# A change to a kernel

A Trainium2 kernel in raw Bass. Each change is traced through the code before it is run; then its result is given, and at the end why.

## The inputs

From the reference program:

~~~python
D_MODEL = 1024
BATCH = 1
SEQ = 512
DEPTH = 2
DEC_BATCH = 1
DEC_SEQ = 32
PAST_LEN = 256
CHUNK = 64
D_MIX = D_MODEL
D_POOL = D_MIX // 4
POOL_WINDOWS = (2, 4, 8, 16)
POOL_GROUP = D_POOL // len(POOL_WINDOWS)
POOL_HIST = max(POOL_WINDOWS) - 1
D_CONF = (D_MIX - D_POOL) // 2
CONF_WIDTH = 31
D_SC = D_MIX - D_POOL - D_CONF
SC_WIDTH = 3
D_IN = D_POOL + 2 * D_CONF + 3 * D_SC
PEER_HEADS = 8
PEER_NKEYS = 128
PEER_EXPERTS = PEER_NKEYS * PEER_NKEYS
PEER_TOPK = 16
PEER_DKEY = 128
PEER_DHALF = PEER_DKEY // 2
PEER_BLOCK = 128
EPS = 1e-6
kernel_name = 'hybrid_pool_conformer_shortconv_peer_step'
_drawn_inputs = setup_inputs
def setup_inputs(seed: int = 0) -> dict:
    key = jax.random.key(seed)
    ks = jax.random.split(key, 24)
    def nrm(k, shape, scale):
        return jax.random.normal(k, shape, jnp.float32) * scale
    return {
        'x_prompt': nrm(ks[0], (BATCH, SEQ, D_MODEL), 1.0),
        'x_sample': nrm(ks[1], (DEC_BATCH, DEC_SEQ, D_MODEL), 1.0),
        'state_pool': nrm(ks[2], (DEPTH, DEC_BATCH, POOL_HIST, D_POOL), 1.0),
        'state_dwconv': nrm(ks[3], (DEPTH, DEC_BATCH, CONF_WIDTH - 1, D_CONF), 0.5),
        'state_shortconv': nrm(ks[4], (DEPTH, DEC_BATCH, SC_WIDTH - 1, D_SC), 1.0),
        'g_mix': 1.0 + nrm(ks[5], (DEPTH, D_MODEL), 0.02),
        'w_in': nrm(ks[6], (DEPTH, D_MODEL, D_IN), D_MODEL ** -0.5),
        'w_pool': nrm(ks[7], (DEPTH, len(POOL_WINDOWS), POOL_GROUP, POOL_GROUP), POOL_GROUP ** -0.5),
        'pool_scale': 1.0 + nrm(ks[8], (DEPTH, D_POOL), 0.02),
        'w_dw': nrm(ks[9], (DEPTH, CONF_WIDTH, D_CONF), CONF_WIDTH ** -0.5),
        'b_dw': nrm(ks[10], (DEPTH, D_CONF), 0.02),
        'ln_g': 1.0 + nrm(ks[11], (DEPTH, D_CONF), 0.02),
        'ln_b': nrm(ks[12], (DEPTH, D_CONF), 0.02),
        'w_sc': nrm(ks[13], (DEPTH, SC_WIDTH, D_SC), SC_WIDTH ** -0.5),
        'w_out': nrm(ks[14], (DEPTH, D_MIX, D_MODEL), D_MIX ** -0.5),
        'g_ffn': 1.0 + nrm(ks[15], (DEPTH, D_MODEL), 0.02),
        'w_q': nrm(ks[16], (DEPTH, D_MODEL, PEER_HEADS * PEER_DKEY), D_MODEL ** -0.5),
        'sub_keys': nrm(ks[17], (DEPTH, PEER_HEADS, 2, PEER_NKEYS, PEER_DHALF), PEER_DHALF ** -0.5),
        'expert_u': nrm(ks[18], (DEPTH, PEER_EXPERTS, D_MODEL), D_MODEL ** -0.5),
        'expert_v': nrm(ks[19], (DEPTH, PEER_EXPERTS, D_MODEL), PEER_HEADS ** -0.5),
        'g_final': 1.0 + nrm(ks[20], (D_MODEL,), 0.02),
    }
def setup_inputs(seed=0):
    import zlib
    import numpy as np
    out = dict(_drawn_inputs(seed))
    spreads = {}
    factors = {'ln_b': 2.804, 'g_final': 2.953}
    for name, (base, spread) in spreads.items():
        noise = np.random.default_rng([zlib.crc32(name.encode()), seed]).standard_normal(out[name].shape)
        drawn = base * np.exp(spread * noise) if base else spread * noise
        out[name] = __import__('jax').numpy.asarray(drawn.astype(out[name].dtype))
    for name, factor in factors.items():
        out[name] = (out[name] * factor).astype(out[name].dtype)
    return out
~~~

## The kernel

This version passes the check below. Parts that the changes do not touch are left out, as marked.

~~~python
import math
from contextlib import ExitStack
import concourse.bass as bass
from concourse import mybir
ALU = mybir.AluOpType
ACT = mybir.ActivationFunctionType
AX = mybir.AxisListType
F32 = mybir.dt.float32
U32 = mybir.dt.uint32
I32 = mybir.dt.int32
P = 128
RING = 10
GROUP = 8
TICKS = 42
EPS = 1e-6
LOWEST = -3.0e38
NORM, NORM_ROWS, TURN_X, HT_SET, PROJ_A, PROJ_B, GATE_SIGMOID, HISTORY, GLU = 0, 1, 2, 3, 4, 6, 6, 6, 7
CONV, PROJ_C, POOLING, SH_COPY, POOL_MIX, POOL_KEEP, SHORT, MEAN, CENTRE = 8, 8, 9, 9, 10, 11, 12, 12, 13
OUT_A, OUT_B, SQUARE, VAR, SCALE, SILU, REPEAT, OUT_C, STATES, X1 = 13, 14, 14, 15, 16, 17, 18, 18, 19, 19
STD2, NORM2, TURN_X1, HT2_SET, QUERY, SCORES, ROUTE, FINISH, LOAD_X = 20, 21, 22, 23, 24, 26, 27, 39, 24
TURN_H = 40
CONV_TICKS = 4
ORDER = [(0, 0), (0, 1), (0, 2), (0, 3), (0, 4), (1, 0), (1, 1), (1, 4), (1, 2), (1, 3)]
U_WEIGHT = [0, 5, 5, 6, 7, 7, 7, 7, 1, 1, 1, 1, 2] + [5] * 11 + [7, 7, 0, 0] + [0] * 14
V_WEIGHT = [4, 3, 3, 2, 3, 3, 3, 3, 6, 7, 7, 7, 6] + [2] * 11 + [3, 3, 3, 5] + [5] * 11 + [3, 3, 3]
U_END = [8, 26, 26, 26, 8, 26, 26, 8, 26, 26]
GELU, WEIGH, TURN = 0, 1, 2
V_PLAN = {0: [(11, 42, 0, 0, 92)], 1: [(0, 25, 0, 92, 128), (29, 42, 1, 0, 56)],
# ... lines 29 to 34 left out
X_PLAN = [("sum", 0, (1, 10), (1, 27)), ("sum", 1, (2, 10), (2, 27)), ("sum", 2, (3, 10), (3, 36)),
# ... lines 36 to 39 left out
SWITCH, SWITCH_W_IN, SWITCH_W_OUT, SWITCH_W_Q = 3, 9, 19, 27
def build(nc, A, O):
    DEPTH, D = A["g_mix"].shape
    SEQ, LS = A["x_prompt"].shape[1], A["x_sample"].shape[1]
    DP, DC, DSC = A["state_pool"].shape[3], A["state_dwconv"].shape[3], A["state_shortconv"].shape[3]
    HP, HC, HS = A["state_pool"].shape[2], A["state_dwconv"].shape[2], A["state_shortconv"].shape[2]
    NE = A["expert_u"].shape[1]
    HEADS, NK, DH = A["sub_keys"].shape[1], A["sub_keys"].shape[3], A["sub_keys"].shape[4]
    TOPK = 16
    KPICK = HEADS * TOPK
    DC8 = D // P
    CP, CC, CS = DP // P, DC // P, DSC // P
    D_IN = DP + 2 * DC + 3 * DSC
    WINDOWS = (2, 4, 8, 16)
    TILES = SEQ // P + 1
    ITEMS = len(ORDER)
    COPIES = P // LS
    SPICK = KPICK // COPIES
    HALVES = 2 * GROUP
    assert (CP, CC, CS, DC8, KPICK, NK, DH, COPIES, SPICK) == (2, 3, 3, 8, 128, 128, 64, 4, 32)
    assert sorted(ORDER) == [(l, k) for l in range(DEPTH) for k in range(TILES)]
    def layer(m):
        return ORDER[m][0]
    def is_sample(m):
        return ORDER[m][1] == TILES - 1
    def first_tile(m):
        return ORDER[m][1] == 0
    def width(m):
        return LS if is_sample(m) else P
    def loads(m):
        return COPIES if is_sample(m) else 1
    def outputs_state(m):
        return ORDER[m][1] >= TILES - 2
    def state_count(m):
        return sum(outputs_state(i) for i in range(m + 1))
    def samples(m):
        return sum(is_sample(i) for i in range(m + 1))
    def above(m):
        return ORDER.index((layer(m) - 1, ORDER[m][1]))
    def share(weight, t0, t1, lo, hi, tick):
        if not t0 <= tick < t1:
            return range(0)
        whole = sum(weight[t0:t1])
        return range(*(lo + math.floor((hi - lo) * sum(weight[t0:t]) / whole + 1e-9) for t in (tick, tick + 1)))
    def picks(n):
        return SPICK if is_sample(n) else KPICK
    def u_at(n, tick):
        return [("u", n, r) for r in share(U_WEIGHT, 0, U_END[n], 0, picks(n), tick)] if 0 <= n < ITEMS else []
    def v_at(n, tick):
        return [("v", v, i) for t0, t1, v, lo, hi in V_PLAN.get(n, ()) for i in share(V_WEIGHT, t0, t1, lo, hi, tick)]
    def merged(some, others):
        both = [((i + 0.5) / len(part), p, key) for p, part in enumerate((some, others)) for i, key in enumerate(part)]
        return [key for _, _, key in sorted(both)]
    FETCHES = [key for n in range(ITEMS + 1) for tick in range(TICKS) for key in merged(u_at(n, tick), v_at(n, tick))]
    AT = {key: i for i, key in enumerate(FETCHES)}
    assert len(AT) == sum(picks(v) + width(v) for v in range(ITEMS))
    def landed(engine, key):
        engine.wait_ge(s_row[AT[key] % RING], 16 * (AT[key] // RING + 1))
    def done(engine, key):
        engine.wait_ge(s_free[AT[key] % RING], AT[key] // RING + 1)
    def last_u(n):
        return "u", n, picks(n) - 1
    def last_v(v):
        return "v", v, width(v) - 1
    def place(v, i):
        return (0, i) if is_sample(v) else (i % 4, i // 4)
    GROUPS = [(v, g) for v in range(ITEMS) for g in range(width(v) // GROUP)]
    def groups_at(n, tick):
        after = v_at(n, tick + 1) if tick + 1 < TICKS else v_at(n + 1, 0)
        return [(v, i // GROUP) for _, v, i in after if i % GROUP == 0]
    assert [g for n in range(ITEMS + 1) for tick in range(TICKS) for g in groups_at(n, tick)] == GROUPS
    def ended(n, tick, ago):
        return [n] if n < ITEMS and tick == U_END[n] + ago else []
    def loads_at(n, tick):
        return [(i, v) for i, (_, v, at, _) in enumerate(X_PLAN) if at == (n, tick)]
    def sums_at(n, tick):
        return [(i, v) for i, (what, v, _, at) in enumerate(X_PLAN) if at == (n, tick) and what != "norm"]
    def norms_at(n, tick):
        return [(i, v) for i, (what, v, _, at) in enumerate(X_PLAN) if at == (n, tick) and what != "sum"]
    SUMS = [v for what, v, _, _ in X_PLAN if what != "norm"]
    NORMS = [v for what, v, _, _ in X_PLAN if what != "sum"]
    assert SUMS == list(range(ITEMS))
    def stored(v):
        return 16 * (X_PLAN.index(next(x for x in X_PLAN if x[0] == "sum" and x[1] == v)) + 1)
    eu = A["expert_u"].rearrange("l e d -> (l e) d")
    ev = A["expert_v"].rearrange("l e d -> (l e) d")
    with ExitStack() as ctx:
        def sb(name, shape, dt=F32):
            return ctx.enter_context(nc.sbuf_tensor(name, shape, dt))
        def ps(name):
            return ctx.enter_context(nc.psum_tensor(name, [P, 1024], F32))
        def sem(name):
            return ctx.enter_context(nc.semaphore(name))
# ... lines 133 to 137 left out
        xb = sb("x_mix", [P, D])
        x_out = sb("x_out", [P, D])
        hT = sb("hT", [P, DC8, P])
        yT = sb("yT", [P, DC8, P])
        qT = yT
        work = sb("work", [P, 2048])
        zbuf = sb("zbuf", [P, CC, HC + P])
        ubuf = sb("ubuf", [P, CP, HP + P])
        mbuf = sb("mbuf", [P, CS, HS + P])
        strip = sb("strip", [P, (HALVES + 1) * LS])
        coefT = sb("coefT", [P, 2, P])
        ids = sb("ids", [P, 2, KPICK], U32)
        idsT = sb("idsT", [P, 3, P], U32)
        gates = sb("gates", [P, KPICK])
        dots = sb("dots", [P, KPICK])
        coef = sb("coef", [P, KPICK])
        idf = sb("idf", [P, KPICK])
        best = sb("best", [P, KPICK])
        ident = sb("ident", [P, P])
        ones = sb("ones", [P, P])
        iota_i = sb("iota_i", [P, TOPK], I32)
        iota_f = sb("iota_f", [P, TOPK])
        w_pool = sb("w_pool_sb", [P, DEPTH, CP, P])
        chan = sb("chan", [P, DEPTH, CC, HC + 1 + 3 + HS + 1])
        gain = sb("gain", [P, DEPTH, 2 * DC8 + CP])
        stat = sb("stat", [P, 16])
# ... lines 164 to 166 left out
        x_mid = nc.dram_tensor("x_mid", [SEQ + LS, D], F32).ap()
        keys_1 = nc.dram_tensor("keys_1", [P, HEADS * NK], F32).ap()
        NCH = HC + 1 + 3 + HS + 1
        TAP, BIAS, LNG, LNB, STAP = 0, HC + 1, HC + 2, HC + 3, HC + 4
        xn = work[:, 0:1024]
        upper = work[:, 1024:2048]
        zc = work[:, 0:384].rearrange("p (c t) -> p c t", c=CC)
        sig = work[:, 384:768].rearrange("p (c t) -> p c t", c=CC)
        lnstd = work[:, 384:512]
        win_a = work[:, 768:768 + CP * (HP + P)].rearrange("p (c t) -> p c t", c=CP)
        win_b = work[:, 1056:1056 + CP * (HP + P)].rearrange("p (c t) -> p c t", c=CP)
        pdif = work[:, 1344:1600].rearrange("p (c t) -> p c t", c=CP)
        shc = work[:, 1600:1984].rearrange("p (c t) -> p c t", c=CS)
        cand = work[:, 0:512].rearrange("p (h a b) -> p h a b", h=2, a=TOPK)
        left = work[:, 512:1024]
        onehot = [work[:, o:o + 512].rearrange("p (h s m) -> p h s m", h=2, s=TOPK) for o in (0, 512)]
        tv = work[:, 1408:1472].rearrange("p (h q k) -> p h q k", h=2, q=2)
        ti = work[:, 1472:1536].bitcast(U32).rearrange("p (h q k) -> p h q k", h=2, q=2)
        tif = work[:, 1536:1600].rearrange("p (h q k) -> p h q k", h=2, q=2)
        bj = work[:, 1600:1632].bitcast(U32).rearrange("p (h k) -> p h k", h=2)
        ab = work[:, 1632:1696].bitcast(U32).rearrange("p (q h k) -> p q h k", q=2, h=2)
        abf = work[:, 1696:1760].rearrange("p (q h k) -> p q h k", q=2, h=2)
        ij = work[:, 1760:1824].rearrange("p (q h k) -> p q h k", q=2, h=2)
        laid = strip[:, LS - 1:LS - 1 + HALVES * LS].rearrange("p (s o) -> p s o", o=LS)[:, :, 0]
        psA, psB, psH, acc = ps("psA"), ps("psB"), ps("psH"), ps("acc")
        def tri(ap):
            return ap.rearrange("p (c t) -> p c t", t=P)
# ... lines 194 to 197 left out
        p_ya = tri(psB[:, 512:768])
        TAPS = HC // CONV_TICKS + 1
        def taps_of(tick):
            return range(TAPS * (tick - CONV), min(TAPS * (tick - CONV + 1), HC + 1))
        STATE_CHUNKS = [(ubuf, c, HP) for c in range(CP)] + [(zbuf, c, HC) for c in range(CC)] + \
# ... lines 203 to 209 left out
        s_wpz = sem("w_pool_cleared")
        s_wp = sem("w_pool_loaded")
# ... lines 212 to 221 left out
        s_pB = sem("second_projection_made")
        s_pC = sem("third_projection_made")
# ... lines 224 to 234 left out
        s_hT = sem("hT_set")
# ... lines 236 to 243 left out
        s_xhat = sem("ln_normed")
        s_pd = sem("pool_diff")
        s_ya = sem("pool_mixed")
        s_sh = sem("s_h_copied")
        s_yp = sem("yT_pool_set")
        s_yb = sem("yT_conf_set")
        s_yc = sem("yT_short_set")
        s_yr = sem("yT_conf_repeated")
        s_nst = sem("new_states_turned")
        s_nsc = sem("new_states_copied")
        s_nso = sem("new_states_stored")
# ... lines 255 to 261 left out
        s_h = sem("h_turned_back")
        s_qT = sem("queries_copied")
        s_sc = sem("first_scores_made")
# ... lines 265 to 274 left out
        s_cturn = sem("coefficients_turned")
# ... lines 276 to 282 left out
        dve_step = sem("dve_step")
        act_step = sem("act_step")
        block = ctx.enter_context(nc.Block())
        def rows_of(m):
            k = ORDER[m][1]
            return slice(k * P, k * P + width(m))
        def x_source(m):
            if layer(m):
                return x_mid[rows_of(m), :]
            if is_sample(m):
                return A["x_sample"][0, :, :]
            return A["x_prompt"][0, m * P:(m + 1) * P, :]
        def x_loads(m):
            return 16 * sum(loads(i) for i in range(m + 1))
        def final_column(v):
            return 4 + 2 * (5, 6, 7, 8, 9).index(v)
        @block.sync
        def _(sp):
            def load_params():
                for l in range(DEPTH):
                    taps = rows[0:NCH, 0, l * DC:(l + 1) * DC]
                    sp.dma_start(taps[TAP:TAP + HC + 1, :], A["w_dw"][l]).then_inc(s_prm, 16)
                    sp.dma_start(taps[BIAS:BIAS + 1, :], A["b_dw"][l:l + 1, :]).then_inc(s_prm, 16)
                    sp.dma_start(taps[LNG:LNG + 1, :], A["ln_g"][l:l + 1, :]).then_inc(s_prm, 16)
                    sp.dma_start(taps[LNB:LNB + 1, :], A["ln_b"][l:l + 1, :]).then_inc(s_prm, 16)
                    sp.dma_start(taps[STAP:NCH, :], A["w_sc"][l]).then_inc(s_prm, 16)
                    for name, r, n in (("g_mix", 0, DC8), ("g_ffn", DC8, DC8), ("pool_scale", 2 * DC8, CP)):
                        sp.dma_start(rows[r:r + n, 1, l * P:(l + 1) * P],
                                     A[name][l].rearrange("(c p) -> c p", p=P)).then_inc(s_prm, 16)
            def load_w_in(l):
                for j in range(4):
                    sp.dma_start(w_in[:, 2 * j:2 * j + 2, :],
                                 A["w_in"][l, 2 * j * P:(2 * j + 2) * P, :].rearrange("(c p) n -> p c n", p=P))\
                        .then_inc(s_win[j], 16)
            def load_w_out(l):
                sp.dma_start(w_out[:, :, :], A["w_out"][l].rearrange("(c p) n -> p c n", p=P)).then_inc(s_wout, 16)
            def load_w_q(l):
                sp.dma_start(w_q[:, :, :], A["w_q"][l].rearrange("(c p) n -> p c n", p=P)).then_inc(s_wq, 16)
            def load_keys():
                for l in range(DEPTH):
                    sp.dma_start(rows[:, 2 + l, :].rearrange("p (h q d) -> p h q d", h=HEADS, q=2),
                                 A["sub_keys"][l].rearrange("h q n d -> n h q d")).then_inc(s_kld, 16)
            def load_w_pool():
                sp.wait_ge(s_wpz, 1)
                for l in range(DEPTH):
                    for g in range(len(WINDOWS)):
                        r = 64 * (g % 2)
                        sp.dma_start(w_pool[r:r + 64, l, g // 2, r:r + 64], A["w_pool"][l, g]).then_inc(s_wp, 16)
            def load_x(m):
                if m:
                    sp.wait_ge(s_xst, 16 * m)
                    sp.wait_ge(s_xn2, m)
                if layer(m):
                    sp.wait_ge(s_xost, stored(above(m)))
                for q in range(loads(m)):
                    n = width(m)
                    sp.dma_start(xb[q * n:(q + 1) * n, :], x_source(m)).then_inc(s_x, 16)
            def load_states(m):
                l = layer(m)
                sp.wait_ge(s_idsT, m)
                sp.dma_start(upper[0:HP, 0:DP], A["state_pool"][l, 0]).then_inc(s_hst, 16)
                sp.dma_start(upper[0:HC, DP:DP + DC], A["state_dwconv"][l, 0]).then_inc(s_hst, 16)
                sp.dma_start(upper[0:HS, DP + DC:D], A["state_shortconv"][l, 0]).then_inc(s_hst, 16)
            def store_states(m):
                l, o = layer(m), "sample" if is_sample(m) else "prompt"
                sp.wait_ge(s_nsc, state_count(m))
                sp.dma_start(O["new_pool_" + o][l, 0], upper[0:HP, 0:DP]).then_inc(s_nso, 16)
                sp.dma_start(O["new_dwconv_" + o][l, 0], upper[0:HC, DP:DP + DC]).then_inc(s_nso, 16)
                sp.dma_start(O["new_shortconv_" + o][l, 0], upper[0:HS, DP + DC:D]).then_inc(s_nso, 16)
# ... lines 352 to 364 left out
            def edges(n, tick):
                for i, v in loads_at(n, tick):
# ... lines 367 to 370 left out
                    sp.wait_ge(s_xst, 16 * (v + 1))
                    sp.dma_start(x_out[0:width(v), :], x_mid[rows_of(v), :]).then_inc(s_xo, 16)
                for i, v in sums_at(n, tick):
                    if X_PLAN[i][0] == "sum":
                        sp.wait_ge(s_yend, v + 1)
                        sp.dma_start(x_mid[rows_of(v), :], x_out[0:width(v), :]).then_inc(s_xost, 16)
                for i, v in norms_at(n, tick):
                    sp.wait_ge(s_fin, NORMS.index(v) + 1)
                    k = ORDER[v][1]
                    dst = O["y_sample"][0] if is_sample(v) else O["y_prompt"][0, k * P:(k + 1) * P, :]
                    sp.dma_start(dst, x_out[0:width(v), :]).then_inc(s_xost, 16)
                if n == SWITCH:
                    before = sum(layer(m) == 0 for m in range(ITEMS))
                    if tick == SWITCH_W_IN:
                        sp.wait_ge(s_pC, before)
                        load_w_in(1)
                    if tick == SWITCH_W_OUT:
                        sp.wait_ge(s_mix, before)
                        load_w_out(1)
                    if tick == SWITCH_W_Q:
                        sp.wait_ge(s_qry, before)
                        load_w_q(1)
                        sp.wait_ge(s_sc2, before)
                        sp.wait_ge(s_k1st, 16)
                        sp.dma_start(keys[:, :, :].rearrange("p h n -> p (h n)"), keys_1).then_inc(s_k1ld, 16)
# ... lines 396 to 401 left out
            load_params()
            load_w_in(0)
            load_keys()
            load_w_pool()
            load_w_out(0)
            load_w_q(0)
            for tick in range(TICKS):
                mixer(0, tick)
            for n in range(ITEMS + 2):
                for tick in range(TICKS):
                    edges(n, tick)
                    if n + 1 < ITEMS:
                        mixer(n + 1, tick)
            sp.wait_ge(s_xost, 16 * len(X_PLAN))
            sp.wait_ge(s_nso, 48 * state_count(ITEMS - 1))
            sp.wait_ge(s_xst, 16 * ITEMS)
        @block.gpsimd
        def _(pool):
            nc.gpsimd.memset(w_pool[:, :, :, :], 0.0).then_inc(s_wpz, 1)
            nc.gpsimd.memset(ident[:, :], 0.0).then_inc(s_const, 1)
            nc.gpsimd.iota(iota_i[:, :], pattern=[[1, TOPK]], base=0, channel_multiplier=0).then_inc(s_const, 1)
            pool.wait_ge(s_const, 2)
            nc.gpsimd.affine_select(out=ident[:, :], in_=ident[:, :], compare_op=ALU.not_equal, fill=1.0,
                                    base=0, pattern=[[-1, P]], channel_multiplier=1).then_inc(s_const, 1)
            for at, (kind, m, i) in enumerate(FETCHES):
                j = at % RING
                if kind == "u":
                    if is_sample(m) and i == 0:
                        pool.wait_ge(s_ids, 4 * m + 4)
                    elif i % SPICK == 0:
                        pool.wait_ge(s_ids, 4 * m + i // SPICK + 1)
                    table, index = eu, ids[:, m % 2, i:i + 1]
                else:
                    if i == 0:
                        pool.wait_ge(s_idsT, m + 1)
                    a, b = place(m, i)
                    table, index = ev, idsT[:, m % 3, LS * a + b:LS * a + b + 1]
                if at >= RING:
                    pool.wait_ge(s_free[j], at // RING)
                nc.gpsimd.indirect_dma_start(out=rows[:, j, :], out_offset=None, in_=table[:, :],
                                             in_offset=bass.IndirectOffsetOnAxis(ap=index, axis=0))\
                    .then_inc(s_row[j], 16)
        @block.scalar
        def _(act):
            steps = [0]
            def step(ins):
                ins.then_inc(act_step, 1)
                steps[0] += 1
            def settle():
                act.wait_ge(act_step, steps[0])
            def rms_std(src, junk, out, n, done):
                step(nc.scalar.activation(junk, src, ACT.Square, accum_out=stat[0:n, out:out + 1]))
                settle()
                nc.scalar.activation(stat[0:n, out + 1:out + 2], stat[0:n, out:out + 1], ACT.Sqrt,
                                     bias=eps[0:n, :], scale=1.0 / D).then_inc(done, 1)
            def norm_rows(m, col, inverted, done):
                act.wait_ge(inverted, m + 1)
                nc.scalar.activation(xn, xb[:, :], ACT.Copy, scale=stat[:, col + 1:col + 2]).then_inc(done, 1)
            def keep_keys():
                act.wait_ge(s_ktT, 1)
                nc.scalar.copy(keys[:, :, :].rearrange("p h n -> p (h n)"), acc[:, :]).then_inc(s_kset, 1)
                nc.scalar.copy(x_out[:, :], psH[:, :]).then_inc(s_k1, 1)
            def mixer(m, tick):
                l = layer(m)
                L = width(m)
                if tick == NORM:
                    act.wait_ge(s_x, x_loads(m))
                    if m == 0:
                        act.wait_ge(s_prmS, 2)
                    else:
                        act.wait_ge(s_idsT, m)
                    rms_std(xb[:, :], psA[:, :], 0, P, s_std1)
                if tick == NORM_ROWS:
                    norm_rows(m, 0, s_inv1, s_xn)
                if tick == GATE_SIGMOID:
                    act.wait_ge(s_pA, m + 1)
                    nc.scalar.activation(sig[:, :, 0:L], p_gate[:, :, 0:L], ACT.Sigmoid).then_inc(s_sig, 1)
                if tick == SH_COPY:
                    act.wait_ge(s_pB, m + 1)
                    nc.scalar.copy(shc[:, :, 0:L], p_sh[:, :, 0:L]).then_inc(s_sh, 1)
                if tick == POOL_KEEP:
                    act.wait_ge(s_ya, m + 1)
                    for c in range(CP):
                        step(nc.scalar.activation(yT[:, c, 0:L], p_ya[:, c, 0:L], ACT.Copy,
# ... lines 486 to 488 left out
                if tick == SQUARE:
                    if m == 0:
                        keep_keys()
                    act.wait_ge(s_d, m + 1)
                    nc.scalar.activation(sig[:, :, 0:L], zc[:, :, 0:L], ACT.Square).then_inc(s_sq, 1)
                if tick == VAR:
                    act.wait_ge(s_var, m + 1)
                    nc.scalar.activation(lnstd[:, 0:L], p_var[:, 0:L], ACT.Sqrt, bias=eps[:, :],
                                         scale=1.0 / DC).then_inc(s_lstd, 1)
                if tick == SILU:
                    act.wait_ge(s_xhat, m + 1)
                    for c in range(CC):
                        step(nc.scalar.activation(yT[:, CP + c, 0:L], zc[:, c, 0:L], ACT.Silu,
# ... lines 502 to 504 left out
                if tick == STD2:
                    act.wait_ge(s_x1, m + 1)
                    rms_std(xb[:, :], psA[:, :], 2, P, s_std2)
                if tick == NORM2:
                    norm_rows(m, 2, s_inv2, s_xn2)
                if tick == SCORES:
                    act.wait_ge(s_qry, m + 1)
                    for q in range(2):
                        nc.scalar.copy(qT[:, 4 * q:4 * q + 4, :], tri(psB[:, 512 * q:512 * q + 512]))\
                            .then_inc(s_qT, 1)
                if tick == FINISH:
                    act.wait_ge(s_e, m + 1)
                    nc.scalar.activation(best[:, :], best[:, :], ACT.Exp).then_inc(s_exp, 1)
            def gelu_of(n):
                done(act, last_u(n))
                cols = picks(n)
                nc.scalar.activation(dots[:, 0:cols], dots[:, 0:cols], ACT.Gelu).then_inc(s_gelu, 1)
            def keep_coefficients(n):
                act.wait_ge(s_cturn, n + 1)
                nc.scalar.copy(coefT[:, n % 2, 0:width(n)], psH[:, 0:width(n)]).then_inc(s_cT, 1)
            def lay_out(v, g):
                k = GROUPS.index((v, g))
                act.wait_ge(s_cT, v + 1)
                if k >= 2:
                    u, before = GROUPS[k - 2]
# ... lines 530 to 537 left out
            def final_std(i, v):
                n = width(v)
                if X_PLAN[i][0] == "both":
                    act.wait_ge(s_yend, v + 1)
                else:
                    act.wait_ge(s_xo, 16 * (i + 1))
                rms_std(x_out[0:n, :], work[0:n, 0:D], final_column(v), n, s_fstd)
# ... lines 545 to 560 left out
        def _(pe):
            def turn(out, in_, n=P):
                return nc.tensor.transpose(out, in_, ident[0:n, 0:n])
            def params():
                pe.wait_ge(s_const, 3)
                pe.wait_ge(s_prm, 16 * 8 * DEPTH)
                for l in range(DEPTH):
                    for c in range(CC):
                        o = (l * CC + c) * 64
                        turn(acc[:, o:o + NCH], rows[0:NCH, 0, l * DC + c * P:l * DC + (c + 1) * P], NCH)
                for l in range(DEPTH):
                    n = 2 * DC8 + CP
                    last = turn(psH[:, l * 64:l * 64 + n], rows[0:n, 1, l * P:(l + 1) * P], n)
                last.then_inc(s_prmT, 1)
            def turn_keys():
                pe.wait_ge(s_kld, 16 * DEPTH)
                pe.wait_ge(s_prmS, 2)
                for l, dst in enumerate((acc, psH)):
                    for h in range(HEADS):
                        last = turn(dst[:, h * P:(h + 1) * P], rows[:, 2 + l, h * P:(h + 1) * P])
                last.then_inc(s_ktT, 1)
            def project_out(m, c, start, stop):
                pe.wait_ge(s_wout, 16 * (layer(m) + 1))
                for half in (0, 512):
                    last = nc.tensor.matmul(psA[:, half:half + 512], yT[:, c, :], w_out[:, c, half:half + 512],
                                            start=start, stop=stop)
                if stop:
                    last.then_inc(s_mix, 1)
            def project(m, dst, first, k):
                pe.wait_ge(s_win[k // 2], 16 * (layer(m) + 1))
                for c in range(DC8):
                    o = first + c * P
                    last = nc.tensor.matmul(dst[:, c * P:c * P + width(m)], w_in[:, k, o:o + P], hT[:, k, 0:width(m)],
                                            start=k == 0 and c % 4 == 0, stop=k == DC8 - 1, skip_group_check=True)
                return last
            def mixer(m, tick):
                l = layer(m)
                L = width(m)
# ... lines 599 to 621 left out
                if tick == PROJ_C:
                    pe.wait_ge(s_z, m + 1)
                    for k in range(DC8):
                        last = nc.tensor.matmul(p_sc2[:, 0, 0:L], w_in[:, k, 2 * D:D_IN], hT[:, k, 0:L],
                                                start=k == 0, stop=k == DC8 - 1)
                    last.then_inc(s_pC, 1)
                if tick == POOL_MIX:
                    pe.wait_ge(s_wp, 16 * DEPTH * len(WINDOWS))
                    pe.wait_ge(s_pd, m + 1)
                    for c in range(CP):
                        last = nc.tensor.matmul(p_ya[:, c, 0:L], w_pool[:, l, c, :], pdif[:, c, 0:L],
                                                start=True, stop=True)
                    last.then_inc(s_ya, 1)
                if tick == MEAN:
                    if m == 0:
# ... lines 637 to 713 left out
            def turn_h(n):
                if n:
                    pe.wait_ge(s_cT, n)
                pe.wait_ge(s_hT2, n + 1)
                for c in range(DC8):
                    last = turn(psH[:, c * P:(c + 1) * P], hT[:, c, :])
                last.then_inc(s_h, 1)
            def turn_coefficients(n):
                pe.wait_ge(s_coef, n + 1)
                if is_sample(n):
                    for q in range(COPIES):
                        r = slice(q * LS, (q + 1) * LS)
                        last = nc.tensor.matmul(psH[r, 0:LS], coef[r, 0:SPICK], ident[r, r], start=True, stop=True)
                else:
                    last = turn(psH[:, 0:P], coef[:, :])
                last.then_inc(s_cturn, 1)
# ... lines 730 to 770 left out
        def _(dve):
            steps = [0]
            def step(ins):
                ins.then_inc(dve_step, 1)
                steps[0] += 1
            def settle(back=0):
                if steps[0] > back:
                    dve.wait_ge(dve_step, steps[0] - back)
            def chain(ins):
                step(ins)
                settle()
# ... lines 782 to 804 left out
            def invert_std(col, n=P):
                return nc.vector.reciprocal(stat[0:n, col + 1:col + 2], stat[0:n, col + 1:col + 2])
            def scale_turned(ps_src, l, first):
                return nc.vector.tensor_tensor(
                    hT[:, :, :], ps_src[:, :].rearrange("p (c t) -> p c t", t=P),
                    gain[:, l, first:first + DC8].unsqueeze(2).to_broadcast([P, DC8, P]), ALU.mult)
# ... lines 811 to 825 left out
            def histories(m):
                for buf, h in ((zbuf, HC), (ubuf, HP), (mbuf, HS)):
                    if first_tile(m):
                        chain(nc.vector.memset(buf[:, :, 0:h], 0.0))
                    elif not is_sample(m):
                        chain(nc.vector.tensor_copy(buf[:, :, 0:h], buf[:, :, P:P + h]))
                yield
            def pool_windows(m):
                L = width(m)
                E = HP + L
# ... lines 836 to 857 left out
            def repeat(first, end):
                step(nc.vector.tensor_copy(
                    yT[:, first:end, LS:P].rearrange("p c (q t) -> p c q t", t=LS),
                    yT[:, first:end, 0:LS].unsqueeze(2).to_broadcast([P, end - first, COPIES - 1, LS])))
# ... lines 862 to 886 left out
            def top16(some):
                back = len(some) - 1
                n = 512 // len(some)
                rest = [left[:, i * n:i * n + values.shape[-1]] for i, (values, _, _) in enumerate(some)]
                for values, out_v, _ in some:
                    step(nc.vector.max(out_v[:, 0:8], values))
                for values, out_v, out_i in some:
                    settle(back)
                    step(nc.vector.max_index(out_i[:, 0:8], out_v[:, 0:8], values))
                yield
                for (values, out_v, _), r in zip(some, rest):
                    step(nc.vector.match_replace(r, out_v[:, 0:8], values, LOWEST))
                yield
                for (_, out_v, _), r in zip(some, rest):
                    settle(back)
                    step(nc.vector.max(out_v[:, 8:16], r))
                for (_, out_v, out_i), r in zip(some, rest):
                    settle(back)
                    step(nc.vector.max_index(out_i[:, 8:16], out_v[:, 8:16], r))
                settle()
            def top_keys(m, pair):
                q = pair // 2
                src = psB if q else psA
                if q:
                    dve.wait_ge(s_sc2, m + 1)
                else:
                    dve.wait_ge(s_sc, m + 1)
                if pair == 0 and outputs_state(m):
                    dve.wait_ge(s_nso, 48 * state_count(m))
                yield from top16([(src[:, o:o + NK], tv[:, h, half, :], ti[:, h, half, :])
                                  for h in range(2) for half in range(2)
                                  for o in (512 * half + NK * (2 * (pair % 2) + h),)])
                chain(nc.vector.tensor_copy(tif[:, :, :, :], ti[:, :, :, :]))
            def top_sums(m, pair):
                for h in range(2):
                    step(nc.vector.tensor_tensor(
                        cand[:, h, :, :], tv[:, h, 0, :].unsqueeze(2).to_broadcast([P, TOPK, TOPK]),
                        tv[:, h, 1, :].unsqueeze(1).to_broadcast([P, TOPK, TOPK]), ALU.add))
                settle()
                yield from top16([(cand[:, h, :, :].rearrange("p a b -> p (a b)"),
                        best[:, (2 * pair + h) * TOPK:(2 * pair + h + 1) * TOPK], bj[:, h, :])
                       for h in range(2)])
            def experts(m, pair):
# ... lines 930 to 953 left out
                if pair == HEADS // 2 - 1:
                    dve.sem_inc(s_idf, 1)
                r, first = (slice(pair * LS, (pair + 1) * LS), 0) if is_sample(m) else (slice(0, P), o)
                chain(nc.vector.tensor_scalar(ids[r, m % 2, first:first + SPICK], idf[r, o:o + SPICK],
                                              float(layer(m) * NE), None, ALU.add))
                dve.sem_inc(s_ids, 1)
            def logits(m):
                b3 = best[:, :].rearrange("p (h k) -> p h k", k=TOPK)
                chain(nc.vector.tensor_copy(hsum[:, :], b3[:, :, 0]))
                chain(nc.vector.tensor_tensor(b3, b3, hsum[:, :].unsqueeze(2).to_broadcast([P, HEADS, TOPK]),
                                              ALU.subtract))
                dve.sem_inc(s_e, 1)
            def turned_ids(m):
                if m >= 3:
                    done(dve, last_v(m - 3))
                dve.wait_ge(s_iT, m + 1)
                chain(nc.vector.tensor_scalar(idsT[:, m % 3, 0:width(m)], psA[:, 0:width(m)], float(layer(m) * NE),
                                              None, ALU.add))
                dve.sem_inc(s_idsT, 1)
            def softmax(m):
                b3 = best[:, :].rearrange("p (h k) -> p h k", k=TOPK)
                dve.wait_ge(s_exp, m + 1)
                chain(nc.vector.tensor_reduce(hsum[:, :], b3, AX.X, ALU.add))
                chain(nc.vector.reciprocal(hsum[:, :], hsum[:, :]))
                chain(nc.vector.tensor_tensor(b3, b3, hsum[:, :].unsqueeze(2).to_broadcast([P, HEADS, TOPK]),
                                              ALU.mult))
                spans = [(slice(q * LS, (q + 1) * LS), slice(q * SPICK, (q + 1) * SPICK)) for q in range(COPIES)] \
                    if is_sample(m) else [(slice(0, P), slice(0, KPICK))]
                for r, cols in spans:
                    step(nc.vector.tensor_copy(gates[r, 0:cols.stop - cols.start], best[r, cols]))
                settle()
            def mixer(m, tick):
# ... lines 986 to 1030 left out
                if tick == REPEAT and is_sample(m):
                    dve.wait_ge(s_yb, m + 1)
                    repeat(CP, CP + CC)
                    settle()
                    dve.sem_inc(s_yr, 1)
                if tick == STATES and outputs_state(m):
                    dve.wait_ge(s_nst, state_count(m))
                    for n, cols in ((HP, slice(0, DP)), (HC, slice(DP, DP + DC)), (HS, slice(DP + DC, D))):
                        step(nc.vector.tensor_copy(upper[0:n, cols], psB[0:n, cols]))
                    settle()
                    dve.sem_inc(s_nsc, 1)
                if tick == X1:
                    dve.wait_ge(s_mix, m + 1)
                    nc.vector.tensor_tensor(xb[:, :], psA[:, :], xb[:, :], ALU.add).then_inc(s_x1, 1)
                if tick == NORM2:
                    dve.wait_ge(s_std2, m + 1)
                    invert_std(2).then_inc(s_inv2, 1)
                if tick == HT2_SET:
                    dve.wait_ge(s_t2, m + 1)
                    scale_turned(psB, l, DC8).then_inc(s_hT2, 1)
                if ROUTE <= tick < FINISH:
                    pair, stage = divmod(tick - ROUTE, 3)
# ... lines 1053 to 1059 left out
            def weigh(n):
                cols = picks(n)
                dve.wait_ge(s_gelu, n + 1)
                if n:
                    dve.wait_ge(s_cturn, n)
                nc.vector.tensor_tensor(coef[:, 0:cols], dots[:, 0:cols], gates[:, 0:cols], ALU.mult)\
                    .then_inc(s_coef, 1)
            def take_row(n, r):
                j = AT["u", n, r] % RING
                if r == 0:
                    dve.wait_ge(s_h, n + 1)
                landed(dve, ("u", n, r))
                nc.vector.tensor_tensor_reduce(rows[:, j, :], rows[:, j, :], psH[:, :], 1.0, 0.0,
                                               ALU.mult, ALU.add, dots[:, r:r + 1]).then_inc(s_free[j], 1)
            def take_sums(i, v):
                n = width(v)
                done(dve, last_v(v))
                dve.wait_ge(s_xo, 16 * (i + 1))
                nc.vector.tensor_tensor(x_out[0:n, :], acc[0:n, :], x_out[0:n, :], ALU.add).then_inc(s_yend, 1)
            def final_norm(v):
                n, col = width(v), final_column(v)
                dve.wait_ge(s_gfin, 16)
                dve.wait_ge(s_fstd, NORMS.index(v) + 1)
                chain(invert_std(col, n))
                nc.vector.scalar_tensor_tensor(out=x_out[0:n, :], in0=x_out[0:n, :], scalar=stat[0:n, col + 1:col + 2],
                                               in1=xb[0:n, :], op0=ALU.mult, op1=ALU.mult).then_inc(s_fin, 1)
# ... lines 1086 to 1104 left out
_INS = ['x_prompt', 'x_sample', 'state_pool', 'state_dwconv', 'state_shortconv', 'g_mix', 'w_in', 'w_pool',
        'pool_scale', 'w_dw', 'b_dw', 'ln_g', 'ln_b', 'w_sc', 'w_out', 'g_ffn', 'w_q', 'sub_keys', 'expert_u',
        'expert_v', 'g_final']
_OUTS = ['y_prompt', 'y_sample', 'new_pool_prompt', 'new_dwconv_prompt', 'new_shortconv_prompt',
         'new_pool_sample', 'new_dwconv_sample', 'new_shortconv_sample']
def kernel(**inputs):
# ... lines 1111 to 1116 left out
    for name in _INS:
        a = _np.ascontiguousarray(inputs[name])
        arrays[f"in_{name}"] = a
        ins[name] = nc.dram_tensor(f"in_{name}", a.shape, _mybir.dt.from_np(a.dtype), kind="ExternalInput").ap()
# ... lines 1121 to 1126 left out
    for name, s in zip(_OUTS, out_shapes):
        outs[name] = nc.dram_tensor(f"out_{name}", tuple(s), _mybir.dt.float32, kind="ExternalOutput").ap()
# ... lines 1129 to 1132 left out
~~~

## The check

Each version is built for the chip and then run in the instruction-level simulator with its race detector on. The run must end, and the outputs must be finite and agree with the reference within bounds. A version can fail by a data race, a semaphore race, a deadlock, NaN or inf, wrong values, a read of memory that it has not written, or a refusal by the build. The simulator fills memory that was never written with NaN and refuses most reads of bytes that still belong to an earlier tile. The race detector takes semaphore waits and drains, with what follows from them, as order. Queue order serves between TensorE's matmuls and transposes, except in the row-tile case below; on another engine it does not order a compute instruction's write after an earlier compute instruction's read, whatever the distance. It also counts as data races, when nothing orders them, two engines on one PSUM bank and 32-partition quadrant, reads included; two matmuls from different row tiles of one tiling mode into one bank and quadrant; and two Pool instructions in which different Q7 cores both read or both write the same 16 partitions, the cores being counted from each operand's start partition. A wait on an engine's compute instruction covers its earlier compute instructions. Most reads of SBUF or PSUM bytes last written under another tensor's name are refused, padding included.

## Change 1, to the kernel above

~~~diff
--- before.py
+++ after.py
@@ -9,7 +9,7 @@
 U32 = mybir.dt.uint32
 I32 = mybir.dt.int32
 P = 128
-RING = 10
+RING = 13
 GROUP = 8
 TICKS = 42
 EPS = 1e-6
@@ -138,26 +138,26 @@
         xb = sb("x_mix", [P, D])
         x_out = sb("x_out", [P, D])
         hT = sb("hT", [P, DC8, P])
-        yT = sb("yT", [P, DC8, P])
-        qT = yT
-        work = sb("work", [P, 2048])
+        yT = hT
+        xn = hT[:, :, :].rearrange("p c t -> p (c t)")
+        work = sb("work", [P, 1440])
         zbuf = sb("zbuf", [P, CC, HC + P])
         ubuf = sb("ubuf", [P, CP, HP + P])
         mbuf = sb("mbuf", [P, CS, HS + P])
         strip = sb("strip", [P, (HALVES + 1) * LS])
         coefT = sb("coefT", [P, 2, P])
-        ids = sb("ids", [P, 2, KPICK], U32)
-        idsT = sb("idsT", [P, 3, P], U32)
+        ids = sb("ids", [P, KPICK], U32)
+        idsT = sb("idsT", [P, 2, P], U32)
         gates = sb("gates", [P, KPICK])
         dots = sb("dots", [P, KPICK])
-        coef = sb("coef", [P, KPICK])
-        idf = sb("idf", [P, KPICK])
+        coef = gates
+        idf = dots
         best = sb("best", [P, KPICK])
         ident = sb("ident", [P, P])
         ones = sb("ones", [P, P])
         iota_i = sb("iota_i", [P, TOPK], I32)
         iota_f = sb("iota_f", [P, TOPK])
-        w_pool = sb("w_pool_sb", [P, DEPTH, CP, P])
+        w_pool = sb("w_pool_sb", [P, CP, P])
         chan = sb("chan", [P, DEPTH, CC, HC + 1 + 3 + HS + 1])
         gain = sb("gain", [P, DEPTH, 2 * DC8 + CP])
         stat = sb("stat", [P, 16])
@@ -168,25 +168,25 @@
         keys_1 = nc.dram_tensor("keys_1", [P, HEADS * NK], F32).ap()
         NCH = HC + 1 + 3 + HS + 1
         TAP, BIAS, LNG, LNB, STAP = 0, HC + 1, HC + 2, HC + 3, HC + 4
-        xn = work[:, 0:1024]
-        upper = work[:, 1024:2048]
+        upper = work[:, 0:1024]
         zc = work[:, 0:384].rearrange("p (c t) -> p c t", c=CC)
         sig = work[:, 384:768].rearrange("p (c t) -> p c t", c=CC)
         lnstd = work[:, 384:512]
-        win_a = work[:, 768:768 + CP * (HP + P)].rearrange("p (c t) -> p c t", c=CP)
-        win_b = work[:, 1056:1056 + CP * (HP + P)].rearrange("p (c t) -> p c t", c=CP)
-        pdif = work[:, 1344:1600].rearrange("p (c t) -> p c t", c=CP)
-        shc = work[:, 1600:1984].rearrange("p (c t) -> p c t", c=CS)
+        win_a = work[:, 384:384 + CP * (HP + P)].rearrange("p (c t) -> p c t", c=CP)
+        win_b = work[:, 672:672 + CP * (HP + P)].rearrange("p (c t) -> p c t", c=CP)
+        pdif = work[:, 960:1216].rearrange("p (c t) -> p c t", c=CP)
+        shc = yT[:, CP + CC:DC8, :]
+        qT = work[:, 0:1024].rearrange("p (h t) -> p h t", t=P)
         cand = work[:, 0:512].rearrange("p (h a b) -> p h a b", h=2, a=TOPK)
         left = work[:, 512:1024]
         onehot = [work[:, o:o + 512].rearrange("p (h s m) -> p h s m", h=2, s=TOPK) for o in (0, 512)]
-        tv = work[:, 1408:1472].rearrange("p (h q k) -> p h q k", h=2, q=2)
-        ti = work[:, 1472:1536].bitcast(U32).rearrange("p (h q k) -> p h q k", h=2, q=2)
-        tif = work[:, 1536:1600].rearrange("p (h q k) -> p h q k", h=2, q=2)
-        bj = work[:, 1600:1632].bitcast(U32).rearrange("p (h k) -> p h k", h=2)
-        ab = work[:, 1632:1696].bitcast(U32).rearrange("p (q h k) -> p q h k", q=2, h=2)
-        abf = work[:, 1696:1760].rearrange("p (q h k) -> p q h k", q=2, h=2)
-        ij = work[:, 1760:1824].rearrange("p (q h k) -> p q h k", q=2, h=2)
+        tv = work[:, 1024:1088].rearrange("p (h q k) -> p h q k", h=2, q=2)
+        ti = work[:, 1088:1152].bitcast(U32).rearrange("p (h q k) -> p h q k", h=2, q=2)
+        tif = work[:, 1152:1216].rearrange("p (h q k) -> p h q k", h=2, q=2)
+        bj = work[:, 1216:1248].bitcast(U32).rearrange("p (h k) -> p h k", h=2)
+        ab = work[:, 1248:1312].bitcast(U32).rearrange("p (q h k) -> p q h k", q=2, h=2)
+        abf = work[:, 1312:1376].rearrange("p (q h k) -> p q h k", q=2, h=2)
+        ij = work[:, 1376:1440].rearrange("p (q h k) -> p q h k", q=2, h=2)
         laid = strip[:, LS - 1:LS - 1 + HALVES * LS].rearrange("p (s o) -> p s o", o=LS)[:, :, 0]
         psA, psB, psH, acc = ps("psA"), ps("psB"), ps("psH"), ps("acc")
         def tri(ap):
@@ -322,12 +322,11 @@
                 for l in range(DEPTH):
                     sp.dma_start(rows[:, 2 + l, :].rearrange("p (h q d) -> p h q d", h=HEADS, q=2),
                                  A["sub_keys"][l].rearrange("h q n d -> n h q d")).then_inc(s_kld, 16)
-            def load_w_pool():
+            def load_w_pool(l):
                 sp.wait_ge(s_wpz, 1)
-                for l in range(DEPTH):
-                    for g in range(len(WINDOWS)):
-                        r = 64 * (g % 2)
-                        sp.dma_start(w_pool[r:r + 64, l, g // 2, r:r + 64], A["w_pool"][l, g]).then_inc(s_wp, 16)
+                for g in range(len(WINDOWS)):
+                    r = 64 * (g % 2)
+                    sp.dma_start(w_pool[r:r + 64, g // 2, r:r + 64], A["w_pool"][l, g]).then_inc(s_wp, 16)
             def load_x(m):
                 if m:
                     sp.wait_ge(s_xst, 16 * m)
@@ -384,6 +383,8 @@
                     if tick == SWITCH_W_IN:
                         sp.wait_ge(s_pC, before)
                         load_w_in(1)
+                        sp.wait_ge(s_ya, before)
+                        load_w_pool(1)
                     if tick == SWITCH_W_OUT:
                         sp.wait_ge(s_mix, before)
                         load_w_out(1)
@@ -402,7 +403,7 @@
             load_params()
             load_w_in(0)
             load_keys()
-            load_w_pool()
+            load_w_pool(0)
             load_w_out(0)
             load_w_q(0)
             for tick in range(TICKS):
@@ -417,7 +418,7 @@
             sp.wait_ge(s_xst, 16 * ITEMS)
         @block.gpsimd
         def _(pool):
-            nc.gpsimd.memset(w_pool[:, :, :, :], 0.0).then_inc(s_wpz, 1)
+            nc.gpsimd.memset(w_pool[:, :, :], 0.0).then_inc(s_wpz, 1)
             nc.gpsimd.memset(ident[:, :], 0.0).then_inc(s_const, 1)
             nc.gpsimd.iota(iota_i[:, :], pattern=[[1, TOPK]], base=0, channel_multiplier=0).then_inc(s_const, 1)
             pool.wait_ge(s_const, 2)
@@ -430,12 +431,12 @@
                         pool.wait_ge(s_ids, 4 * m + 4)
                     elif i % SPICK == 0:
                         pool.wait_ge(s_ids, 4 * m + i // SPICK + 1)
-                    table, index = eu, ids[:, m % 2, i:i + 1]
+                    table, index = eu, ids[:, i:i + 1]
                 else:
                     if i == 0:
                         pool.wait_ge(s_idsT, m + 1)
                     a, b = place(m, i)
-                    table, index = ev, idsT[:, m % 3, LS * a + b:LS * a + b + 1]
+                    table, index = ev, idsT[:, m % 2, LS * a + b:LS * a + b + 1]
                 if at >= RING:
                     pool.wait_ge(s_free[j], at // RING)
                 nc.gpsimd.indirect_dma_start(out=rows[:, j, :], out_offset=None, in_=table[:, :],
@@ -456,6 +457,8 @@
                                      bias=eps[0:n, :], scale=1.0 / D).then_inc(done, 1)
             def norm_rows(m, col, inverted, done):
                 act.wait_ge(inverted, m + 1)
+                if m and col == 0:
+                    act.wait_ge(s_h, m)
                 nc.scalar.activation(xn, xb[:, :], ACT.Copy, scale=stat[:, col + 1:col + 2]).then_inc(done, 1)
             def keep_keys():
                 act.wait_ge(s_ktT, 1)
@@ -477,7 +480,7 @@
                     act.wait_ge(s_pA, m + 1)
                     nc.scalar.activation(sig[:, :, 0:L], p_gate[:, :, 0:L], ACT.Sigmoid).then_inc(s_sig, 1)
                 if tick == SH_COPY:
-                    act.wait_ge(s_pB, m + 1)
+                    act.wait_ge(s_pC, m + 1)
                     nc.scalar.copy(shc[:, :, 0:L], p_sh[:, :, 0:L]).then_inc(s_sh, 1)
                 if tick == POOL_KEEP:
                     act.wait_ge(s_ya, m + 1)
@@ -509,6 +512,8 @@
                     norm_rows(m, 2, s_inv2, s_xn2)
                 if tick == SCORES:
                     act.wait_ge(s_qry, m + 1)
+                    if outputs_state(m):
+                        act.wait_ge(s_nso, 48 * state_count(m))
                     for q in range(2):
                         nc.scalar.copy(qT[:, 4 * q:4 * q + 4, :], tri(psB[:, 512 * q:512 * q + 512]))\
                             .then_inc(s_qT, 1)
@@ -626,10 +631,10 @@
                                                 start=k == 0, stop=k == DC8 - 1)
                     last.then_inc(s_pC, 1)
                 if tick == POOL_MIX:
-                    pe.wait_ge(s_wp, 16 * DEPTH * len(WINDOWS))
+                    pe.wait_ge(s_wp, 16 * (l + 1) * len(WINDOWS))
                     pe.wait_ge(s_pd, m + 1)
                     for c in range(CP):
-                        last = nc.tensor.matmul(p_ya[:, c, 0:L], w_pool[:, l, c, :], pdif[:, c, 0:L],
+                        last = nc.tensor.matmul(p_ya[:, c, 0:L], w_pool[:, c, :], pdif[:, c, 0:L],
                                                 start=True, stop=True)
                     last.then_inc(s_ya, 1)
                 if tick == MEAN:
@@ -907,12 +912,9 @@
             def top_keys(m, pair):
                 q = pair // 2
                 src = psB if q else psA
-                if q:
+                if pair == 0:
+                    dve.wait_ge(s_sc, m + 1)
                     dve.wait_ge(s_sc2, m + 1)
-                else:
-                    dve.wait_ge(s_sc, m + 1)
-                if pair == 0 and outputs_state(m):
-                    dve.wait_ge(s_nso, 48 * state_count(m))
                 yield from top16([(src[:, o:o + NK], tv[:, h, half, :], ti[:, h, half, :])
                                   for h in range(2) for half in range(2)
                                   for o in (512 * half + NK * (2 * (pair % 2) + h),)])
@@ -954,7 +956,7 @@
                 if pair == HEADS // 2 - 1:
                     dve.sem_inc(s_idf, 1)
                 r, first = (slice(pair * LS, (pair + 1) * LS), 0) if is_sample(m) else (slice(0, P), o)
-                chain(nc.vector.tensor_scalar(ids[r, m % 2, first:first + SPICK], idf[r, o:o + SPICK],
+                chain(nc.vector.tensor_scalar(ids[r, first:first + SPICK], idf[r, o:o + SPICK],
                                               float(layer(m) * NE), None, ALU.add))
                 dve.sem_inc(s_ids, 1)
             def logits(m):
@@ -964,15 +966,17 @@
                                               ALU.subtract))
                 dve.sem_inc(s_e, 1)
             def turned_ids(m):
-                if m >= 3:
-                    done(dve, last_v(m - 3))
+                if m >= 2:
+                    done(dve, last_v(m - 2))
                 dve.wait_ge(s_iT, m + 1)
-                chain(nc.vector.tensor_scalar(idsT[:, m % 3, 0:width(m)], psA[:, 0:width(m)], float(layer(m) * NE),
+                chain(nc.vector.tensor_scalar(idsT[:, m % 2, 0:width(m)], psA[:, 0:width(m)], float(layer(m) * NE),
                                               None, ALU.add))
                 dve.sem_inc(s_idsT, 1)
             def softmax(m):
                 b3 = best[:, :].rearrange("p (h k) -> p h k", k=TOPK)
                 dve.wait_ge(s_exp, m + 1)
+                if m:
+                    dve.wait_ge(s_cturn, m)
                 chain(nc.vector.tensor_reduce(hsum[:, :], b3, AX.X, ALU.add))
                 chain(nc.vector.reciprocal(hsum[:, :], hsum[:, :]))
                 chain(nc.vector.tensor_tensor(b3, b3, hsum[:, :].unsqueeze(2).to_broadcast([P, HEADS, TOPK]),
@@ -1035,6 +1039,7 @@
                     dve.sem_inc(s_yr, 1)
                 if tick == STATES and outputs_state(m):
                     dve.wait_ge(s_nst, state_count(m))
+                    dve.wait_ge(s_yb, m + 1)
                     for n, cols in ((HP, slice(0, DP)), (HC, slice(DP, DP + DC)), (HS, slice(DP + DC, D))):
                         step(nc.vector.tensor_copy(upper[0:n, cols], psB[0:n, cols]))
                     settle()
@@ -1060,8 +1065,6 @@
             def weigh(n):
                 cols = picks(n)
                 dve.wait_ge(s_gelu, n + 1)
-                if n:
-                    dve.wait_ge(s_cturn, n)
                 nc.vector.tensor_tensor(coef[:, 0:cols], dots[:, 0:cols], gates[:, 0:cols], ALU.mult)\
                     .then_inc(s_coef, 1)
             def take_row(n, r):
~~~

### Trace

1. Hunks in order.
- `RING` 10 to 13: the gather ring, its slots and `s_row`/`s_free`.
- `yT = hT`, `xn` is hT flattened, and `work` shrinks to 1440 columns.
- `ids` becomes single, `idsT` has two slots, `coef = gates`, `idf = dots`, `w_pool` holds one layer.
- `upper` moves to work 0:1024, `win_a` 384:670, `win_b` 672:958, `pdif` 960:1216, `qT` 0:1024, the routing scratch 1024:1440, and `shc` to yT chunks 5 to 7.
- `load_w_pool(l)` runs at start and at slot 3, tick 9, behind `s_ya`.
- Pool drops the parity index and uses `m % 2`.
- ACT gains waits on `s_h` and `s_nso`, and SH_COPY waits `s_pC`.
- PE waits `s_wp` per layer.
- DVE `top_keys` waits both score semaphores; `turned_ids` waits v(m-2); `softmax` waits `s_cturn`; STATES waits `s_yb`; `weigh` loses its wait.

2. Space. The rows grow by 3 × 4096 = 12288 B. The savings are yT 4096, work 2432, ids 512, idsT 512, coef and idf 1024, w_pool 1024, together 9600. Net growth is 2688 B. With w_in 69632, w_out and w_q 65536, keys 4096 and rows 53248 taken from their shapes in use, those five give 192512. xb, x_out and hT add 12288, work 5760, the three history buffers 4600, strip 2176, coefT 1024, ids and idsT 1536, five 512-byte tiles 2560, iota 128, w_pool 1024, chan 888, gain 144, stat 64: 224704 B, plus a few small hidden tiles. The old total is 222016, already above the roughly 208 KiB that the Trainium skill gives as usable after DMA scratch, so that reserve is evidently not taken in full here. Against 224 KiB = 229376 the new total leaves about 4.6 KB for the hidden tiles and whatever DMA scratch is taken. Six more semaphores are small beside the 256 on the core, of which some are reserved.

3. Does the larger ring upset its counts? Use `at` goes to slot at % 13, lands at 16·(at//13+1), and Pool waits `s_free[j] >= at // RING`. Use 13 needs 1, use 26 needs 2. Each reuse of a slot follows its own release. Parameters occupy rows 0 to 3 before `s_ids`, which gathers await. Consistent.

4. hT as xn, first norm. ACT writes hT at tick 1. The last reader of the previous hT is `turn_h(m-1)`, which increments `s_h`; the new `act.wait_ge(s_h, m)` reaches it, and earlier PE reads with it. `turn_h(m-1)` itself needs `s_cT` at m-1, set by ACT for item m-2, earlier in ACT's program, so no cycle appears. HT_SET then overwrites xn from the turned copy; its wait is unprinted, but the data come from those transposes.

5. hT as yT. POOL_KEEP writes chunks 0 and 1 after `s_ya`; PE issued all projections before POOL_MIX and completes in order. SH_COPY writes chunks 5 to 7 after `s_pC`, whose last matmul follows every `hT[:, k, ...]` read. Under the old `s_pB` this would have raced with PROJ_C; the changed line closes it. SILU follows `s_xhat`, later still. How `short_conv` reads shc and writes its result in the same chunks is left out.

6. Second norm. ACT overwrites hT after `s_inv2`, which comes from `s_std2`, from `s_x1`, from DVE's wait on `s_mix`. The output projections have read yT. HT2_SET waits `s_t2` before rewriting. Closed.

7. `upper` over zc, sig and lnstd. At STATES DVE writes 0:1024 while SILU could still read zc: the added `dve.wait_ge(s_yb, m + 1)` closes that. PE's pdif read, including 960:1024, precedes `s_ya`, which ACT awaited before SILU. After that the store DMA reads upper until ACT writes qT at tick 26; nothing else printed touches work in between, as xn has left it. ACT waits `s_nso` at 48·state_count, so the store is complete.

8. `upper` at the start of a sample item. `load_states` waits `s_idsT`, so routing is finished. Then sigmoid writes 384:768 after `s_pA`, and those columns hold loaded state. Does PE turn the states before its `s_pA` matmul? PE lines 599 to 621 are left out, so the order cannot be read. This is an open risk of a race, not a finding. For taps writing zc, DVE itself takes the histories first.

9. Pool windows over sig. DVE reads sig at GLU and writes win_a from tick 9; taps at tick 8 stand between. A self-wait there would order read before write, but both bodies are left out. SQUARE writes sig after `s_d`, past the windows, and pdif lies above 768.

10. qT in work. ACT's write follows `s_qry`, hence DVE's HT2_SET and everything before it. Its own SILU reads are behind `s_yb`, `s_mix` and the norm chain. The first DVE write over qT is match_replace into `left`, after the new waits on both `s_sc` and `s_sc2`; so all score matmuls have read qT. PE's second scores need ACT's copies, which the printed code does not tie to DVE routing.

11. idf over dots. Item n's last u row is at tick 25, gelu at 26, weigh at 27; `experts` for item n+1 first writes idf at tick 29. Queue order does not order DVE's read before that write, but `top16` and `chain` wait on `dve_step` after weigh. The next `take_row` follows `turned_ids`, which waits `s_iT`, so PE has read idf. Slots with U_END 8 have more room.

12. ids single. Rows of item n have all been awaited by `landed` on DVE by tick 25; `experts` rewrites ids at 29. The gathers have finished reading their indices.

13. coef over gates. weigh multiplies in place with identical access patterns. softmax(m) waits `s_cturn` m before rewriting gates, which replaces the removed wait. That turn is at slot m-1, tick 28 at most, ahead of softmax after tick 39.

14. idsT with two slots: can `turned_ids(m)` deadlock? For m = 2 it needs v(0), done by slot 1 tick 25, before tick 39. For m = 3 and m = 4, X_PLAN sums v(1) at (2,27) and v(2) at (3,36), both before the same slot's tick 39. Later V_PLAN rows are left out; a v(m-2) extending into slot m would stall the ring. Nothing printed shows that.

15. w_pool. Layer 0 needs 16·4 = 64 and only those four DMAs exist until reload. Reload waits `s_ya` 5, item 4's mix at tick 10, and layer 1 waits 128. SP blocks at tick 9 and has passed the history tick 6; the next sum load printed is (3,10), needed at 36. No cycle. Off-diagonal zeros survive because only diagonal blocks are written.

16. final_std uses work[0:n, 0:D] as junk. `final_norm` reads g_final from xb, so xb must be free of the last mixer's x; ACT's FINISH wait on `s_e` for item 9 and its `s_nso` wait cover the new tenants of work if the norms lie in slot 9 or later. The plan rows are left out.

17. Weighing. Every printed alias has a wait that closes it. The riskiest new access is ACT's write into hT while PE may still turn h, closed by `act.wait_ge(s_h, m)`. The residual risks are step 8's sigmoid over loaded states (a race) and step 14's unseen plan (a deadlock). The forecast is a pass, with moderate confidence.

Verdict before the run: it passes the check (chance of passing: 66 in 100).

### Result

The version passed the check. It also gave the right result on a Trainium2 chip.

## Why change 1 passed

A near version failed with a data race:

~~~text
RaceCondition: Single-core race (core 0)
WRITE(work) without proper synchronization with prior op READ(work) which is Activation instruction #101, but this WRITE is only synchronized with Activation instructions through #100.
Prior Instruction I-9239 : ACT Activation wait:S[ln_normed]>=4 out=[dt.float32@hT_set+256:[[1024, 128], [1, 128]]] in=[dt.float32@work_set:[[1440, 128], [1, 128]], dt.float32@chan_set+33:[[222, 128], [1, 1]], dt.float32@chan_set+32:[[222, 128], [1, 1]], 0] func=ActivationFunctionType.Silu  update:S[act_step]++1
[cut]
~~~

From that version to this one:

~~~diff
--- before.py
+++ after.py
@@ -1040,4 +1040,5 @@
                 if tick == STATES and outputs_state(m):
                     dve.wait_ge(s_nst, state_count(m))
+                    dve.wait_ge(s_yb, m + 1)
                     for n, cols in ((HP, slice(0, DP)), (HC, slice(DP, DP + DC)), (HS, slice(DP + DC, D))):
                         step(nc.vector.tensor_copy(upper[0:n, cols], psB[0:n, cols]))
~~~

The tightest place is the STATES copy into `upper`. In the earlier kernel `upper` was `work[:, 1024:2048]`, and disjoint columns kept it off `zc` in 0:384. Now `upper = work[:, 0:1024]` covers `zc`, which ACT reads in SILU at tick 17; DVE writes `upper` at tick 19.

The near version waited there only on `s_nst`. The message names that ACT read: `ln_normed` >= 4 means m = 3, the input starts at `work_set` offset 0 (`zc[:, 0]`), and the output at `hT_set+256` is chunk `CP` = 2. The WRITE was ordered only through Activation #100, and the Silu is #101. The writer is not named; the one-line difference makes it the STATES copy. Item 3 is `(0, 3)`, the first with `outputs_state`.

The added `dve.wait_ge(s_yb, m + 1)` orders the copy after SILU. Items 4 and 7 already waited on `s_yb` in REPEAT, so the line matters for items 3 and 9. The rule, from the message and the check, is that a wait covers ACT only as far as its event follows ACT's instructions: `s_nst` reached Activation #100 and left the Silu read, #101, unordered.

Several other aliases have printed waits too: `s_pC` for `shc`, `s_h` for `xn`, `s_nso` for `qT`, and `s_cturn` in `softmax`.

The trace in hindsight. Step 7 decided it: it names the SILU read of `zc` and closes it with `s_yb`, the pair seen in the near version.

Step 7's "nothing else printed touches work in between" is unsupported, because `final_std` writes `work[0:n, 0:D]` and its times lie in left-out `X_PLAN` rows. Steps 5, 8, 9, 14 and 16 rest partly on left-out lines; steps 11 to 13 assume the unprinted placing of `experts` and `softmax`. Step 17's "Every printed alias has a wait that closes it" claims more than step 9, which found no printed wait for `win_a` over `sig`.

In the simulator the pass settles step 8's doubt over sigmoid and the loaded states, step 9's window overlap and step 14's possible stall. The build also settles step 2's space: 224704 bytes recount correctly. The chip run gave the right result, which alone proves no ordering.

To carry over. When a buffer is moved onto columns that another engine still reads, check that the new writer waits on that reader's completion on every path; a wait on one branch, as in REPEAT for sample items, leaves the other items open.
